# Shorter start-up: split first memory load, transpose and preparation, first weight split on the vector engine, tensor-engine warm-up matmuls

A Trainium2 kernel in raw Bass, reviewed for correctness before it was run.

## The reference

~~~python
import jax, jax.numpy as jnp
from jax import lax
import numpy as np
D_MODEL = 2048
BATCH = 1
SEQ = 256
DEPTH = 1
CHUNK = 64
Q_BLOCK = 128
MEM_LEN = 256
EPS = 1e-6
CONV_WIDTH = 1024
SHORT_CONV_K = 3
DIFF_HEADS = 8
DIFF_QK_DIM = 64
DIFF_V_DIM = 2 * DIFF_QK_DIM
DIFF_QK_WIDTH = DIFF_HEADS * 2 * DIFF_QK_DIM
DIFF_WIDTH = DIFF_HEADS * DIFF_V_DIM
CROSS_HEADS = 4
CROSS_HEAD_DIM = 256
CROSS_WIDTH = CROSS_HEADS * CROSS_HEAD_DIM
N_BRANCH = 3
D_FF = 5632
FFN_CONV_K = 3
IN_SPLITS = (CONV_WIDTH, CONV_WIDTH, CONV_WIDTH, DIFF_QK_WIDTH, DIFF_QK_WIDTH, DIFF_WIDTH, CROSS_WIDTH)
IN_WIDTH = sum(IN_SPLITS)
IN_OFFSETS = tuple(int(o) for o in np.cumsum(IN_SPLITS)[:-1])
kernel_name = "hybrid_gated_conv_diffattn_memxattn_block"
def rmsnorm(x, g):
    xf = x.astype(jnp.float32)
    y = xf * lax.rsqrt(jnp.mean(xf * xf, axis=-1, keepdims=True) + EPS)
    return (y * g.astype(jnp.float32)).astype(x.dtype)
def causal_dwconv(u, w):
    k = w.shape[0]
    return lax.conv_general_dilated(
        u, w[:, None, :].astype(u.dtype), window_strides=(1,), padding=[(k - 1, 0)],
        dimension_numbers=("NWC", "WIO", "NWC"), feature_group_count=u.shape[-1])
def short_conv_mixer(b, c, v, conv_w):
    return b * causal_dwconv(c * v, conv_w)
def diff_attention(q, k, v, lq1, lk1, lq2, lk2, g_sub, lambda_init):
    bsz, seq = q.shape[0], q.shape[1]
    n_blocks = seq // Q_BLOCK
    lam = (jnp.exp(jnp.sum(lq1.astype(jnp.float32) * lk1.astype(jnp.float32)))
           - jnp.exp(jnp.sum(lq2.astype(jnp.float32) * lk2.astype(jnp.float32)))
           + lambda_init)
    qh = q.transpose(0, 2, 3, 1, 4)
    kh = k.transpose(0, 2, 3, 1, 4)
    vh = v.transpose(0, 2, 1, 3)
    q_blocks = jnp.moveaxis(
        qh.reshape(bsz, DIFF_HEADS, 2, n_blocks, Q_BLOCK, DIFF_QK_DIM), 3, 0)
    key_chunk = jnp.arange(seq, dtype=jnp.int32) // CHUNK
    scale = DIFF_QK_DIM ** -0.5
    def block(args):
        qb, start = args
        s = jnp.einsum("bhcqd,bhckd->bhcqk", qb, kh,
                       preferred_element_type=jnp.float32) * scale
        q_chunk = (start + jnp.arange(Q_BLOCK, dtype=jnp.int32)) // CHUNK
        mask = key_chunk[None, :] <= q_chunk[:, None]
        p = jax.nn.softmax(jnp.where(mask, s, -jnp.inf), axis=-1)
        a = p[:, :, 0] - lam * p[:, :, 1]
        return jnp.einsum("bhqk,bhkd->bhqd", a.astype(vh.dtype), vh)
    starts = jnp.arange(n_blocks, dtype=jnp.int32) * Q_BLOCK
    o = lax.map(block, (q_blocks, starts))
    o = o.transpose(1, 0, 3, 2, 4).reshape(bsz, seq, DIFF_HEADS, DIFF_V_DIM)
    o = rmsnorm(o, g_sub) * (1.0 - lambda_init)
    return o.reshape(bsz, seq, DIFF_WIDTH)
def memory_cross_attention(q, mem_n, w_kv):
    bsz, seq = q.shape[0], q.shape[1]
    kv = mem_n @ w_kv
    k, v = jnp.split(kv, 2, axis=-1)
    k = k.reshape(bsz, -1, CROSS_HEADS, CROSS_HEAD_DIM)
    v = v.reshape(bsz, -1, CROSS_HEADS, CROSS_HEAD_DIM)
    s = jnp.einsum("bqhd,bkhd->bhqk", q, k, preferred_element_type=jnp.float32) * CROSS_HEAD_DIM ** -0.5
    p = jax.nn.softmax(s, axis=-1)
    o = jnp.einsum("bhqk,bkhd->bqhd", p.astype(v.dtype), v)
    return o.reshape(bsz, seq, CROSS_WIDTH)
def setup_inputs(seed: int = 0) -> dict:
    key = jax.random.key(seed)
    ks = jax.random.split(key, 26)
    def nrm(k, shape, scale):
        return jax.random.normal(k, shape, jnp.float32) * scale
    def gain(k, shape):
        return 1.0 + 0.05 * jax.random.normal(k, shape, jnp.float32)
    L, D = DEPTH, D_MODEL
    return {
        "x": nrm(ks[0], (BATCH, SEQ, D), 1.0),
        "mem": nrm(ks[1], (BATCH, MEM_LEN, D), 1.0),
        "g_mix_pre": gain(ks[2], (L, D)),
        "w_in": nrm(ks[3], (L, D, IN_WIDTH), D ** -0.5),
        "w_gate": nrm(ks[4], (L, D, N_BRANCH * D), D ** -0.5),
        "b_gate": nrm(ks[5], (L, N_BRANCH * D), 0.02),
        "conv_w": nrm(ks[6], (L, SHORT_CONV_K, CONV_WIDTH), SHORT_CONV_K ** -0.5),
        "w_conv_out": nrm(ks[7], (L, CONV_WIDTH, D), CONV_WIDTH ** -0.5),
        "lambda_q1": nrm(ks[8], (L, DIFF_QK_DIM), 0.1),
        "lambda_k1": nrm(ks[9], (L, DIFF_QK_DIM), 0.1),
        "lambda_q2": nrm(ks[10], (L, DIFF_QK_DIM), 0.1),
        "lambda_k2": nrm(ks[11], (L, DIFF_QK_DIM), 0.1),
        "g_diff_sub": gain(ks[12], (L, DIFF_V_DIM)),
        "w_diff_out": nrm(ks[13], (L, DIFF_WIDTH, D), DIFF_WIDTH ** -0.5),
        "g_mem": gain(ks[14], (L, D)),
        "w_mem_kv": nrm(ks[15], (L, D, 2 * CROSS_WIDTH), D ** -0.5),
        "w_cross_out": nrm(ks[16], (L, CROSS_WIDTH, D), CROSS_WIDTH ** -0.5),
        "w_o": nrm(ks[17], (L, D, D), D ** -0.5),
        "g_mix_post": gain(ks[18], (L, D)),
        "g_ffn_pre": gain(ks[19], (L, D)),
        "w_up": nrm(ks[20], (L, D, 2 * D_FF), D ** -0.5),
        "ffn_conv_w": nrm(ks[21], (L, FFN_CONV_K, 2 * D_FF), FFN_CONV_K ** -0.5),
        "w_down": nrm(ks[22], (L, D_FF, D), D_FF ** -0.5),
        "g_ffn_post": gain(ks[23], (L, D)),
    }
def reference(x, mem, g_mix_pre, w_in, w_gate, b_gate, conv_w, w_conv_out,
              lambda_q1, lambda_k1, lambda_q2, lambda_k2, g_diff_sub, w_diff_out,
              g_mem, w_mem_kv, w_cross_out, w_o, g_mix_post,
              g_ffn_pre, w_up, ffn_conv_w, w_down, g_ffn_post):
    bsz, seq = x.shape[0], x.shape[1]
    for l in range(DEPTH):
        lambda_init = 0.8 - 0.6 * float(np.exp(-0.3 * l))
        h = rmsnorm(x, g_mix_pre[l])
        proj = h @ w_in[l]
        cb, cc, cv, dq, dk, dv, xq = jnp.split(proj, IN_OFFSETS, axis=-1)
        y_conv = short_conv_mixer(cb, cc, cv, conv_w[l]) @ w_conv_out[l]
        y_diff = diff_attention(
            dq.reshape(bsz, seq, DIFF_HEADS, 2, DIFF_QK_DIM),
            dk.reshape(bsz, seq, DIFF_HEADS, 2, DIFF_QK_DIM),
            dv.reshape(bsz, seq, DIFF_HEADS, DIFF_V_DIM),
            lambda_q1[l], lambda_k1[l], lambda_q2[l], lambda_k2[l],
            g_diff_sub[l], lambda_init) @ w_diff_out[l]
        y_cross = memory_cross_attention(
            xq.reshape(bsz, seq, CROSS_HEADS, CROSS_HEAD_DIM),
            rmsnorm(mem, g_mem[l]), w_mem_kv[l]) @ w_cross_out[l]
        gates = jax.nn.sigmoid(h @ w_gate[l] + b_gate[l])
        g_a, g_b, g_c = jnp.split(gates, N_BRANCH, axis=-1)
        merged = g_a * y_conv + g_b * y_diff + g_c * y_cross
        x = x + rmsnorm(merged @ w_o[l], g_mix_post[l])
        h = rmsnorm(x, g_ffn_pre[l])
        u = causal_dwconv(h @ w_up[l], ffn_conv_w[l])
        gate, val = jnp.split(u, 2, axis=-1)
        x = x + rmsnorm((jax.nn.silu(gate) * val) @ w_down[l], g_ffn_post[l])
    return x
_drawn_inputs = setup_inputs
def setup_inputs(seed=0):
    import zlib
    import numpy as np
    out = dict(_drawn_inputs(seed))
    spreads = {}
    factors = {'b_gate': 8.0, 'lambda_k1': 8.0, 'lambda_q2': 8.0, 'g_mem': 8.0}
    for name, (base, spread) in spreads.items():
        noise = np.random.default_rng([zlib.crc32(name.encode()), seed]).standard_normal(out[name].shape)
        drawn = base * np.exp(spread * noise) if base else spread * noise
        out[name] = __import__('jax').numpy.asarray(drawn.astype(out[name].dtype))
    for name, factor in factors.items():
        out[name] = (out[name] * factor).astype(out[name].dtype)
    return out
~~~

## The kernel before

This version passed the check below.

Parts that the change does not touch are left out, as marked.

~~~python
from contextlib import ExitStack
import concourse.bass as bass
from concourse import mybir
F32 = mybir.dt.float32
F32R = mybir.dt.float32r
ALU = mybir.AluOpType
ACT = mybir.ActivationFunctionType
AX = mybir.AxisListType
P = 128
NT = 2
TOK = NT * P
CW = 512
BPC = CW // P
KB = 2
RING = 4
EPS = 1e-6
LAMBDA_INIT = 0.8 - 0.6 * 1.0
AHEAD = 1
def build_block_kernel(nc, x, mem, g_mix_pre, w_in, w_gate, b_gate, conv_w, w_conv_out,
                       lambda_q1, lambda_k1, lambda_q2, lambda_k2, g_diff_sub, w_diff_out,
                       g_mem, w_mem_kv, w_cross_out, w_o, g_mix_post,
                       g_ffn_pre, w_up, ffn_conv_w, w_down, g_ffn_post, out):
    D = x.shape[2]
    CONV = conv_w.shape[2]
    FF = w_down.shape[1]
    CROSS = w_cross_out.shape[1]
    DIFF = w_diff_out.shape[1]
    DH, DQK = 8, 64
    CH, CHD = 4, CROSS // 4
    DK = D // P
    HK = CONV // P
    FK = FF // P
    NCH = D // CW
    NUP = FF // CW
    GATE_OF = (0, 2, 1)
    assert x.shape[1] == TOK and mem.shape[1] == TOK and DIFF == DH * P and CONV == DIFF == CROSS
    in_cols = {"cb": 0, "cc": CONV, "cv": 2 * CONV, "dq": 3 * CONV, "dk": 4 * CONV, "dv": 5 * CONV, "xq": 6 * CONV}
    proj = [("mv", 0), ("mv", 1), ("mk", 0), ("mk", 1), ("xq", 0), ("xq", 1),
            ("cc", 0), ("cv", 0), ("cc", 1), ("cv", 1), ("cb", 0), ("cb", 1),
            ("dq", 0), ("dq", 1), ("dk", 0), ("dk", 1), ("dv", 0), ("dv", 1)]
    NP = len(proj)
    turned = [p for p in proj if p[0] in ("mk", "xq", "cv", "cb", "dq", "dk")]
    TI = {p: k for k, p in enumerate(turned)}
    X_PREP = [(1, 7), (2, 7), (3, 7), (4, 5)]
    CROSS_STEP = 7
    T_MERGE = len(turned)
    T_UP = T_MERGE + NCH
    CB = DK // KB
    OB = HK // KB
    DB = FK // KB
    DBV = -(-DB // RING) * RING
    SB = CB + OB
    N_BR = NP * CB
    N_O = N_BR + 3 * NCH * SB
    N_UP = N_O + NCH * CB
    N_DN = N_UP + 2 * NUP * CB
    E_BR = NP // 2
    E_O = E_BR + 3 * NCH
    E_UP = E_O + NCH // 2
    E_DN = E_UP + NUP
    with ExitStack() as ctx:
        def sem(name):
            return ctx.enter_context(nc.semaphore(name))
        K = 1024
        base = -(-nc.sbuf_base // 32) * 32
        CONST, CONST_SIZE = 48 * K, 3 * K + 512
        RA = CONST + CONST_SIZE
        RB = RA + 32 * K
        RD = RB + 32 * K
        RC = RD + 76 * K
        ctx.enter_context(nc.sbuf_tensor("arena", [P, (RC + 16 * K) // 4], F32))
# ... lines 72 to 86 left out
        NV = 2 * DK + 3 * HK + 1
# ... lines 88 to 148 left out
        convT = at("convT", RD + 56 * K, [P, HK, TOK])
        y_tmp = at("y_tmp", RD + 64 * K, [P, BPC, TOK])
        p_cross = at("p_cross", RD + 68 * K, [P, NT, TOK])
        p_crossT = at("p_crossT", RD + 70 * K, [P, NT, TOK])
# ... lines 153 to 169 left out
        act_lo = at("act_lo", RB + 44 * K, [P, FK, TOK], F32R)
        up_stage = at("up_stage", RB + 88 * K, [P, NT, CW])
        conv_g = at("conv_g", RB + 92 * K, [P, BPC, TOK])
        conv_v = at("conv_v", RB + 96 * K, [P, BPC, TOK])
        prod = at("prod", RB + 100 * K, [P, BPC, TOK])
        down_junk = at("down_junk", RB + 104 * K, [P, CW])
        PS = ctx.enter_context(nc.psum_tensor("PS", [P, 8, CW], F32))
        ACC = [PS[:, 0:2, :], PS[:, 2:4, :]]
        TURN = PS[:, 4:6, :].rearrange("p b (c t) -> p (b c) t", t=TOK)
        SCORE = PS[:, 6:8, :]
        SCORE_T = PS[:, 6:8, :].rearrange("p b (c t) -> p (b c) t", t=TOK)
        mem_in = [sem(f"mem_in{g}") for g in range(NCH)]
        x_in = [sem(f"x_in{g}") for g in range(NCH)]
        gmem_in, vec_in, lam_in, up_rows_in = (sem(n) for n in ("gmem_in", "vec_in", "lam_in", "up_rows_in"))
        bias_in, xres_in, gpost_in, glast_in = (sem(n) for n in ("bias_in", "xres_in", "gpost_in", "glast_in"))
        raw_in = [sem(f"raw_in{s}") for s in range(RING)]
        stream_pace = sem("stream_pace")
        norm_pace = sem("norm_pace")
        hi_ready = sem("hi_ready")
        lo_ready = sem("lo_ready")
        block_done = sem("block_done")
        evacuated = [sem("evacuated0"), sem("evacuated1")]
        ident_ready, zero_ready, const_turned, const_ready = (sem(n) for n in ("ident_ready", "zero_ready", "const_turned", "const_ready"))
        prep_turned, prep_hi, prep_lo = (sem(n) for n in ("prep_turned", "prep_hi", "prep_lo"))
        squares = sem("squares")
        rms_ready = sem("rms_ready")
        rms_mean = sem("rms_mean")
        lam_mul, lam_dot, lam_e, lam_ready = (sem(n) for n in ("lam_mul", "lam_dot", "lam_e", "lam_ready"))
        turned_done = sem("turned_done")
        turned_read = sem("turned_read")
        tap0, tap1 = sem("tap0"), sem("tap1")
        yconv_hi, yconv_lo = sem("yconv_hi"), sem("yconv_lo")
        x_scores, x_top, x_exp, x_norm, x_inv = (sem(n) for n in ("x_scores", "x_top", "x_exp", "x_norm", "x_inv"))
        x_pT, x_pT_sb, x_oT, x_hi, x_lo, x_max = (sem(n) for n in ("x_pT", "x_pT_sb", "x_oT", "x_hi", "x_lo", "x_max"))
        d_qk, d_scores, d_mask, d_max, d_top, d_exp = (sem(n) for n in ("d_qk", "d_scores", "d_mask", "d_max", "d_top", "d_exp"))
        d_inv, d_scaled, d_a, d_aT, d_aT_sb, d_o = (sem(n) for n in ("d_inv", "d_scaled", "d_a", "d_aT", "d_aT_sb", "d_o"))
# ... lines 206 to 210 left out
        block = ctx.enter_context(nc.Block())
        def cols(w, k0, c0):
            return w[0, k0 * P:(k0 + KB) * P, bass.ds(c0, CW)].rearrange("(c p) n -> p c n", p=P)
        def down_landed(j, i):
            per_chunk = len(range(i % RING, DB, RING))
            return 4 * N_DN + 16 * (j * per_chunk + i // RING + 1)
        @block.sync
        def _(sp):
            def load(n, i, w, k0, c0):
                if not isinstance(n, int) or n + i >= RING:
                    sp.wait_ge(lo_ready, n + i - RING + 1)
                    if not isinstance(n, int):
                        sp.sem_inc(stream_pace, 1)
                sp.dma_start(raw[i % RING][:], cols(w, k0, c0)).then_inc(raw_in[i % RING], 16)
            def constants():
                for dst, src in ((vec_rows[0:DK, :], g_mix_pre[0].rearrange("(b p) -> b p", p=P)),
                                 (vec_rows[DK:2 * DK, :], g_ffn_pre[0].rearrange("(b p) -> b p", p=P)),
                                 (vec_rows[2 * DK:2 * DK + 3 * HK, :], conv_w[0].rearrange("k (b p) -> (k b) p", p=P)),
                                 (vec_rows[2 * DK + 3 * HK:NV, :], g_diff_sub)):
                    sp.dma_start(dst, src).then_inc(vec_in, 16)
                sp.dma_start(up_rows[0:2 * FK, :, :], ffn_conv_w[0].rearrange("k (b p) -> b k p", p=P)).then_inc(up_rows_in, 16)
                for n, l in enumerate((lambda_q1, lambda_k1, lambda_q2, lambda_k2)):
                    sp.dma_start(lam_rows[:, n, :], l[0].partition_broadcast(P)).then_inc(lam_in, 16)
            for c, (name, half) in enumerate(proj):
                for i in range(CB):
                    if c == 0 and i < NCH:
                        sp.dma_start(mem_sb[:, :, i * CW:(i + 1) * CW],
                                     mem[0, :, i * CW:(i + 1) * CW].rearrange("(t p) n -> p t n", p=P)).then_inc(mem_in[i], 16)
                    if name == "mk":
                        load(c * CB, i, w_mem_kv, i * KB, half * CW)
                    elif name == "mv":
                        load(c * CB, i, w_mem_kv, i * KB, CROSS + half * CW)
                    else:
                        load(c * CB, i, w_in, i * KB, in_cols[name] + half * CW)
                    if c == 0 and i == NCH - 1:
                        constants()
                    if c == 0 and i >= NCH:
                        g = i - NCH
                        sp.dma_start(x_sb[:, :, g * CW:(g + 1) * CW],
                                     x[0, :, g * CW:(g + 1) * CW].rearrange("(t p) n -> p t n", p=P)).then_inc(x_in[g], 16)
            def branch_step(r, j):
                q = NCH * r + j
                n = N_BR + SB * q
                for i in range(CB):
                    load(n, i, w_gate, i * KB, GATE_OF[r] * D + j * CW)
                    if r == 1 and isinstance(j, int) and i in (5, 7):
                        t = (5, 7).index(i)
                        sp.wait_ge(block_done, N_BR + SB * NCH)
                        sp.dma_start(x_res[:, t, :], x[0, t * P:(t + 1) * P, :]).then_inc(xres_in, 16)
                    if i == 4:
                        sp.wait_ge(evacuated[0], E_BR + q)
                        if not isinstance(q, int):
                            sp.sem_inc(stream_pace, 1)
                        sp.dma_start(bias_bc[:], b_gate[0, bass.ds(GATE_OF[r] * D + j * CW, CW)].partition_broadcast(P)).then_inc(bias_in, 16)
                for i in range(OB):
                    load(n, CB + i, (w_conv_out, w_cross_out, w_diff_out)[r], i * KB, j * CW)
            for r in range(3):
                branch_step(r, 0)
                if r == 2:
                    sp.wait_ge(block_done, N_BR + SB * 2 * NCH)
                    sp.dma_start(g_post[:], g_mix_post[0, :].partition_broadcast(P)).then_inc(gpost_in, 16)
                with sp.Fori(1, NCH) as j:
                    branch_step(r, j)
            for j in range(NCH):
                for i in range(CB):
                    load(N_O + j * CB, i, w_o, i * KB, j * CW)
            with sp.Fori(0, NUP) as j:
                for i in range(CB):
                    load(N_UP + 2 * CB * j, i, w_up, i * KB, j * CW)
                for i in range(CB):
                    load(N_UP + 2 * CB * j, CB + i, w_up, i * KB, FF + j * CW)
            def down_chunk(j):
                for i in range(DB):
                    load(N_DN + DBV * j, i, w_down, i * KB, j * CW)
                    if i == 6 and isinstance(j, int):
                        sp.wait_ge(block_done, N_DN)
                        sp.dma_start(g_last[:], g_ffn_post[0, :].partition_broadcast(P)).then_inc(glast_in, 16)
            down_chunk(0)
            with sp.Fori(1, NCH) as j:
                down_chunk(j)
            for g in range(NCH):
                for t in range(NT):
                    sp.wait_ge(out_ready, NT * g + t + 1)
                    sp.dma_start(out[0, t * P:(t + 1) * P, g * CW:(g + 1) * CW],
                                 y_down[:, t, g * CW:(g + 1) * CW]).then_inc(out_stored, 16)
            sp.wait_ge(out_stored, 16 * NT * NCH)
        @block.gpsimd
        def _(pool):
            nc.gpsimd.memset(ident[:], 0.0).then_inc(zero_ready, 1)
            nc.gpsimd.memset(minus_half[:], -0.5).then_inc(zero_ready, 1)
            pool.wait_ge(zero_ready, 2)
            nc.gpsimd.affine_select(out=ident[:], in_=ident[:], compare_op=ALU.not_equal, fill=1.0, base=0,
                                    pattern=[[-1, P]], channel_multiplier=1).then_inc(ident_ready, 1)
            rms_count = [0]
            def rms(dst, sums, width):
                nc.gpsimd.tensor_scalar(mean_sq[:], sums, 1.0 / width, EPS, ALU.mult, ALU.add).then_inc(rms_mean, 1)
                rms_count[0] += 1
                pool.wait_ge(rms_mean, rms_count[0])
                nc.gpsimd.tensor_tensor(dst, mean_sq[:], minus_half[:], ALU.pow).then_inc(rms_ready, 1)
                pool.wait_ge(rms_ready, rms_count[0])
            pool.wait_ge(squares, 2)
# ... lines 312 to 335 left out
            rms(r_out[:], sq_down[:], D)
        @block.scalar
        def _(act):
            act.dma_start(gmem_rows[0:DK, :], g_mem[0].rearrange("(b p) -> b p", p=P)).then_inc(gmem_in, 16)
            act.sem_inc(down_sq, AHEAD)
            act.wait_ge(zero_ready, 2)
            nc.scalar.activation(table_warm[:], minus_half[:], ACT.Exp)
            def split(n, i, landed=None, inc=1):
                act.wait_ge(raw_in[i % RING], 4 * n + 16 * (i // RING + 1) if landed is None else landed)
                if not isinstance(n, int) or n + i >= RING:
                    act.wait_ge(block_done, n + i - RING + 1)
                nc.scalar.activation(w_hi[i % RING][:], raw[i % RING][:], ACT.Copy).then_inc(hi_ready, inc)
            def prepare(G, g, src, gains, dst):
                act.wait_ge(prep_turned, G + 1)
                for b in range(BPC):
                    last = nc.scalar.activation(dst[:, BPC * g + b, :], src[:, b, :], ACT.Copy,
                                                scale=gains[:, BPC * g + b:BPC * g + b + 1])
                    if b % KB == KB - 1:
                        last.then_inc(prep_hi, 1)
            def row_squares(n, src, dst, t):
                if n:
                    act.wait_ge(squares, n)
                nc.scalar.activation(junk_wide[:], src[:, t, :], ACT.Square, accum_out=dst[:, t:t + 1]).then_inc(squares, 1)
            def evacuate(c, n_end, dst, scale):
                act.wait_ge(block_done, n_end)
                for t in range(NT):
                    last = nc.scalar.activation(dst[:, t, :], ACC[c % 2][:, t, :], ACT.Copy, scale=scale[:, t:t + 1])
                last.then_inc(evacuated[c % 2], 1)
            def after_projection(c):
# ... lines 365 to 371 left out
                if name == "mv":
                    evacuate(c, n_end, mv_tok[:, :, s], r_mem)
                elif name == "dv":
                    evacuate(c, n_end, v_tok[:, :, s], r_x)
                elif name == "cc":
                    if half:
                        act.wait_ge(evacuated[(c - 1) % 2], (c - 1) // 2 + 1)
                    evacuate(c, n_end, cc_sb, r_x)
                elif name != "cv":
                    if TI[proj[c]]:
                        act.wait_ge(turned_done, TI[proj[c]])
                    evacuate(c, n_end, stage, r_mem if name == "mk" else r_x)
            def first_tap(k, dst, taps):
                act.wait_ge(turned_done, k + 1)
                for b in range(BPC):
                    last = nc.scalar.activation(dst[:, b, :], TURN[:, b, :], ACT.Copy, scale=taps[b])
                last.then_inc(tap0, 1)
            def cross_exp(h):
                act.wait_ge(x_top, h + 1)
                for t in range(NT):
                    last = nc.scalar.activation(p_cross[:, t, :], PS[:, 6, t * TOK:(t + 1) * TOK], ACT.Exp,
                                                bias=neg_top[:, 0, t:t + 1], scale=CHD ** -0.5,
                                                accum_out=psum_e[:, 0, t:t + 1])
                last.then_inc(x_exp, 1)
            act.wait_ge(const_ready, 1)
            prepare(0, 0, TURN, gmem_v, memT_hi)
            for c, (name, half) in enumerate(proj):
                for i in range(CB):
                    split(c * CB, i)
                    if i == 3 and c:
                        after_projection(c - 1)
                    if c == 0 and i in (1, 3, 5):
                        g = (i + 1) // 2
                        prepare(g, g, (TURN, SCORE_T)[g % 2], gmem_v, memT_hi)
                    if c == 0 and i >= 6:
                        row_squares(i - 6, mem_sb, sq_mem, i - 6)
                    if (c, i) in X_PREP:
                        g = X_PREP.index((c, i))
                        if g == 0:
                            act.wait_ge(const_ready, 3)
                        prepare(NCH + g, g, SCORE_T, g_pre_v, hT_hi)
                    if c == 1 and i in (4, 5):
                        if i == 4:
# ... lines 415 to 420 left out
                    if i == 5 and c and proj[c - 1][0] == "cv":
                        hp = proj[c - 1][1]
                        first_tap(TI[proj[c - 1]], convT[:, BPC * hp:BPC * (hp + 1), :],
                                  [taps_v[:, 2 * HK + BPC * hp + b:2 * HK + BPC * hp + b + 1] for b in range(BPC)])
                    if i == 6 and c and proj[c - 1][0] == "cb":
                        hp = proj[c - 1][1]
                        act.wait_ge(turned_read, TI[proj[c - 1]] + 1)
                        nc.scalar.activation(y_conv_hi[:, BPC * hp:BPC * (hp + 1), :], y_tmp[:], ACT.Copy).then_inc(yconv_hi, 1)
                    h = c - CROSS_STEP
                    if 0 <= h < CH:
# ... lines 431 to 439 left out
            def merge_hi(j):
                act.wait_ge(turned_done, T_MERGE + j + 1)
                nc.scalar.activation(mixT_hi[:, bass.ds(BPC * j, BPC), :], TURN, ACT.Copy, scale=0.5).then_inc(mix_hi, 1)
            def branch_step(r, j, jp):
                q = NCH * r + j
# ... lines 445 to 495 left out
            def up_evacuate(k, n_end, parity):
# ... lines 497 to 500 left out
                last.then_inc(evacuated[parity], 1)
            def up_first_tap(k, dst, blk):
                act.wait_ge(turned_done, k + 1)
                for b in range(BPC):
                    last = nc.scalar.activation(dst[:, b, :], TURN[:, b, :], ACT.Copy, scale=up_taps[:, 2, bass.ds(blk + b, 1)])
                last.then_inc(tap0, 1)
            def value_done(j, i):
# ... lines 508 to 512 left out
                if i == 7:
                    act.wait_ge(prod_done, AHEAD + j + 1)
                    nc.scalar.activation(act_hi[:, bass.ds(BPC * j, BPC), :], prod[:], ACT.Copy).then_inc(act_hi_done, 1)
            def up_step(j, jp):
                n = N_UP + 2 * CB * j
                for i in range(CB):
# ... lines 519 to 521 left out
                    elif i == 2:
                        mix_squares(NCH - 1)
                        for g in range(NCH):
                            prepare(2 * NCH + g, g, (SCORE_T, TURN)[g % 2], g_ffn_v, h2_hi)
                        for t in range(NT):
                            act.wait_ge(mix_sq, NT * NCH + t)
# ... lines 528 to 530 left out
                for i in range(CB):
                    split(n, CB + i)
                    if i == 3:
                        if jp is None:
                            act.wait_ge(rms_ready, 4)
                        up_evacuate(T_UP + 2 * j, n + CB, 0)
                    if i == 5:
                        if jp is not None:
                            act.wait_ge(prod_done, AHEAD + j)
                        up_first_tap(T_UP + 2 * j, conv_g, BPC * j)
                    if i == 6:
                        act.wait_ge(turned_read, T_UP + 2 * j + 1)
# ... lines 543 to 552 left out
            def down_chunk(j, jp):
                for i in range(DB):
                    split(N_DN + DBV * j, i, down_landed(j, i), 1 if i < DB - 1 else 1 + DBV - DB)
                    if jp is None:
                        value_done(NUP - 1, i)
                    elif i == 3:
                        down_squares(jp)
            down_chunk(0, None)
            with act.Fori(1, NCH) as j:
                down_chunk(j, j - 1)
            down_squares(NCH - 1)
        @block.vector
        def _(dve):
            def split(n, i, inc=1):
                dve.wait_ge(hi_ready, n + i + 1)
                nc.vector.tensor_tensor(w_lo[i % RING][:], raw[i % RING][:], w_hi[i % RING][:].bitcast(F32),
                                        ALU.subtract).then_inc(lo_ready, inc)
            def prepare(G, g, src, gains, hi, lo):
                for b in range(BPC):
                    kb = BPC * g + b
                    if b % KB == 0:
                        dve.wait_ge(prep_hi, 2 * G + b // KB + 1)
                    last = nc.vector.scalar_tensor_tensor(out=lo[:, kb, :], in0=src[:, b, :], scalar=gains[:, kb:kb + 1],
                                                          in1=hi[:, kb, :].bitcast(F32), op0=ALU.mult, op1=ALU.subtract)
                    if b % KB == KB - 1:
                        last.then_inc(prep_lo, 1)
            dve.sem_inc(prod_done, AHEAD)
            dve.sem_inc(act_lo_done, AHEAD)
            dve.wait_ge(const_turned, 1)
            nc.vector.tensor_copy(gmem_v[:], PS[:, 0, 0:DK]).then_inc(const_ready, 1)
            dve.wait_ge(const_ready, 1)
            prepare(0, 0, TURN, gmem_v, memT_hi, memT_lo)
            def constants():
                dve.wait_ge(const_turned, 2)
                nc.vector.tensor_copy(vecs[:], PS[:, 2, 0:NV]).then_inc(const_ready, 1)
                nc.vector.tensor_copy(up_taps[:], PS[:, 3, 0:6 * FK].rearrange("p (k b) -> p k b", k=3)).then_inc(const_ready, 1)
                dve.wait_ge(const_ready, 3)
                nc.vector.tensor_scalar(g_sub[:], vecs[:, NV - 1:NV], 1.0 - LAMBDA_INIT, None, ALU.mult).then_inc(const_ready, 1)
                dve.wait_ge(lam_in, 64)
                nc.vector.tensor_tensor(lam_prod[:], lam_rows[:, 0:4:2, :], lam_rows[:, 1:4:2, :], ALU.mult).then_inc(lam_mul, 1)
                dve.wait_ge(lam_mul, 1)
                nc.vector.tensor_reduce(lam_dots[:], lam_prod[:], AX.X, ALU.add).then_inc(lam_dot, 1)
            def turned_conv(k, dst, taps):
                dve.wait_ge(tap0, conv_count(k) + 1)
                for b in range(BPC):
                    last = nc.vector.scalar_tensor_tensor(out=dst[:, b, 1:TOK], in0=TURN[:, b, 0:TOK - 1], scalar=taps(1, b),
                                                          in1=dst[:, b, 1:TOK], op0=ALU.mult, op1=ALU.add)
                last.then_inc(tap1, 1)
                dve.wait_ge(tap1, conv_count(k) + 1)
                for b in range(BPC):
                    last = nc.vector.scalar_tensor_tensor(out=dst[:, b, 2:TOK], in0=TURN[:, b, 0:TOK - 2], scalar=taps(0, b),
                                                          in1=dst[:, b, 2:TOK], op0=ALU.mult, op1=ALU.add)
                last.then_inc(turned_read, 1)
            def conv_count(k):
# ... lines 607 to 609 left out
            def after_projection(c, i):
                name, half = proj[c]
                k = TI.get(proj[c])
                s = slice(half * BPC, (half + 1) * BPC)
                if i == 3 and name == "cv":
                    dve.wait_ge(turned_done, k)
# ... lines 616 to 621 left out
                if i == 5 and name == "cv":
                    turned_conv(k, convT[:, s, :], lambda m, b: taps_v[:, m * HK + half * BPC + b:m * HK + half * BPC + b + 1])
                if i == 5 and name in ("mk", "xq", "dq", "dk"):
                    dve.wait_ge(turned_done, k + 1)
                    dst = {"mk": mkT, "xq": xqT, "dq": qT, "dk": kT}[name]
                    nc.vector.tensor_copy(dst[:, s, :], TURN).then_inc(turned_read, 1)
                if i == 5 and name == "cb":
                    dve.wait_ge(turned_done, k + 1)
                    if half == 0:
                        dve.wait_ge(turned_read, TI[("cv", 1)] + 1)
                    else:
                        dve.wait_ge(yconv_lo, 1)
                    nc.vector.tensor_tensor(y_tmp[:], TURN, convT[:, s, :], ALU.mult).then_inc(turned_read, 1)
                if i == 6 and name == "cb":
                    dve.wait_ge(yconv_hi, half + 1)
                    nc.vector.tensor_tensor(y_conv_lo[:, s, :], y_tmp[:], y_conv_hi[:, s, :].bitcast(F32),
                                            ALU.subtract).then_inc(yconv_lo, 1)
            for c, (name, half) in enumerate(proj):
                for i in range(CB):
                    split(c * CB, i)
                    if c:
                        after_projection(c - 1, i)
                    if c == 0 and i in (1, 3, 5):
                        g = (i + 1) // 2
                        prepare(g, g, (TURN, SCORE_T)[g % 2], gmem_v, memT_hi, memT_lo)
                    if c == 1 and i == 0:
                        constants()
                    if (c, i) in X_PREP:
                        g = X_PREP.index((c, i))
                        prepare(NCH + g, g, SCORE_T, g_pre_v, hT_hi, hT_lo)
                    if c == 2 and i == 0:
                        dve.wait_ge(lam_e, 1)
# ... lines 654 to 676 left out
            def gate_product(r, jp, q_prev):
# ... lines 678 to 680 left out
                for t in range(NT):
                    dst = merged[:, t, bass.ds(jp * CW, CW)] if first else gated[:, t, :]
                    last = nc.vector.scalar_tensor_tensor(out=dst, in0=gate_tanh[:, t, :], scalar=1.0, in1=ACC[1][:, t, :],
                                                          op0=ALU.add, op1=ALU.mult)
                last.then_inc(evacuated[1], 1)
                if not first:
                    dve.wait_ge(evacuated[1], E_BR + q_prev + 1)
                    m = merged[:, :, bass.ds(jp * CW, CW)]
                    if r == 2:
                        dve.wait_ge(turned_done, T_MERGE + jp)
                    nc.vector.tensor_tensor(m if r == 1 else stage[:], m, gated[:], ALU.add).then_inc(gated_sum, 1)
                    dve.wait_ge(gated_sum, q_prev - NCH + 1)
            def merge_lo(j):
# ... lines 694 to 775 left out
            def value_done(j, i):
# ... lines 777 to 783 left out
                if i == 7:
                    dve.wait_ge(act_hi_done, j + 1)
                    nc.vector.tensor_tensor(act_lo[:, bass.ds(BPC * j, BPC), :], prod[:],
                                            act_hi[:, bass.ds(BPC * j, BPC), :].bitcast(F32), ALU.subtract).then_inc(act_lo_done, 1)
            def new_x():
                dve.wait_ge(mix_sq, NT * NCH)
# ... lines 790 to 828 left out
            def down_chunk(j, jp):
                for i in range(DB):
                    split(N_DN + DBV * j, i, 1 if i < DB - 1 else 1 + DBV - DB)
                    if jp is None:
                        value_done(NUP - 1, i)
                    elif i == 3:
                        down_out(jp)
            down_chunk(0, None)
# ... lines 837 to 844 left out
            for g in range(NCH):
                s = slice(g * CW, (g + 1) * CW)
                for t in range(NT):
                    nc.vector.scalar_tensor_tensor(out=y_down[:, t, s], in0=y_down[:, t, s], scalar=r_out[:, t:t + 1],
                                                   in1=x_res[:, t, s], op0=ALU.mult, op1=ALU.add).then_inc(out_ready, 1)
        @block.tensor
        def _(pe):
            def multiply(n, i, nblk, hi, lo, acc, inc=1):
                pe.wait_ge(lo_ready, n + i + 1)
                for c in range(KB):
                    k = KB * i + c
                    first, last_k = k == 0, k == KB * nblk - 1
                    for t in range(NT):
                        s = slice(t * P, (t + 1) * P)
                        o = acc(t)
                        a_hi, a_lo, b_hi, b_lo = hi[:, k, s], lo[:, k, s], w_hi[i % RING][:, c, :], w_lo[i % RING][:, c, :]
                        nc.tensor.matmul(o, a_hi, b_hi, start=first, stop=False)
                        nc.tensor.matmul(o, a_hi, b_lo, start=False, stop=False)
                        last = nc.tensor.matmul(o, a_lo, b_hi, start=False, stop=last_k)
                last.then_inc(block_done, inc)
            def turn(src, dst, signal):
                for t in range(NT):
                    for b in range(BPC):
                        last = nc.tensor.transpose(dst[:, b, t * P:(t + 1) * P], src[:, t, b * P:(b + 1) * P], ident[:])
                last.then_inc(signal, 1)
            pe.wait_ge(ident_ready, 1)
            pe.wait_ge(gmem_in, 16)
            nc.tensor.transpose(PS[:, 0, 0:DK], gmem_rows[0:DK, :], ident[0:DK, 0:DK]).then_inc(const_turned, 1)
            def turn_memory(g):
                if g >= 2:
                    pe.wait_ge(prep_lo, 2 * (g - 1))
                pe.wait_ge(mem_in[g], 16)
                turn(mem_sb[:, :, g * CW:(g + 1) * CW], (TURN, SCORE_T)[g % 2], prep_turned)
            def turn_constants():
                pe.wait_ge(vec_in, 64)
                pe.wait_ge(up_rows_in, 16)
                nc.tensor.transpose(PS[:, 2, 0:NV], vec_rows[0:NV, :], ident[0:NV, 0:NV])
                for k in range(3):
                    last = nc.tensor.transpose(PS[:, 3, k * 2 * FK:(k + 1) * 2 * FK], up_rows[0:2 * FK, k, :], ident[0:2 * FK, 0:2 * FK])
                last.then_inc(const_turned, 1)
            turn_memory(0)
            turn_memory(1)
            pe.wait_ge(const_ready, 1)
            for c, (name, half) in enumerate(proj):
                acc = ACC[c % 2]
                if c >= 2:
                    pe.wait_ge(evacuated[c % 2], c // 2)
                elif c == 1:
                    pe.wait_ge(const_ready, 3)
                on_mem = name in ("mk", "mv")
                for i in range(CB):
                    if c == 0 or c == NCH:
                        pe.wait_ge(prep_lo, (0 if c == 0 else 2 * NCH) + i + 1)
                    multiply(c * CB, i, CB, memT_hi if on_mem else hT_hi, memT_lo if on_mem else hT_lo, lambda t: acc[:, t, :])
                    if i == 1 and c and proj[c - 1] in TI:
                        k = TI[proj[c - 1]]
                        pe.wait_ge(evacuated[(c - 1) % 2], (c - 1) // 2 + 1)
                        if k:
                            pe.wait_ge(turned_read, k)
                        turn(stage, TURN, turned_done)
                    if c == 0 and i in (0, 2):
                        turn_memory(2 + i // 2)
                    if c == 0 and i == CB - 1:
                        turn_constants()
                    if (c, i + 4) in X_PREP:
                        g = X_PREP.index((c, i + 4))
                        pe.wait_ge(x_in[g], 16)
                        pe.wait_ge(prep_lo, 2 * (NCH + g))
                        turn(x_sb[:, :, g * CW:(g + 1) * CW], SCORE_T, prep_turned)
                    h = c - CROSS_STEP
                    if 0 <= h < CH:
                        if i == 0:
# ... lines 917 to 919 left out
                            for t in range(NT):
                                for kk in range(2):
                                    last = nc.tensor.matmul(PS[:, 6, t * TOK:(t + 1) * TOK], xqT[:, 2 * h + kk, t * P:(t + 1) * P],
                                                            mkT[:, 2 * h + kk, :], start=kk == 0, stop=kk == 1)
                            last.then_inc(x_scores, 1)
                        if i == 3:
                            pe.wait_ge(x_norm, h + 1)
                            for kb in range(NT):
                                for t in range(NT):
                                    last = nc.tensor.transpose(PS[:, 7, kb * TOK + t * P:kb * TOK + (t + 1) * P],
                                                               p_cross[:, t, kb * P:(kb + 1) * P], ident[:])
                            last.then_inc(x_pT, 1)
# ... lines 932 to 943 left out
            def branch_step(r, j, jp):
# ... lines 945 to 947 left out
                for i in range(SB):
# ... lines 949 to 958 left out
                    if r < 2:
# ... lines 960 to 971 left out
                        if i == 4:
# ... lines 973 to 977 left out
                            nc.tensor.matmul(PS[:, 5, P:2 * P], a_diffT[:, P:2 * P], v0, start=True, stop=False)
                            nc.tensor.matmul(PS[:, 5, P:2 * P], a_diffT[:, 2 * P:3 * P], v1, start=False, stop=True).then_inc(d_o, 1)
                        if i == 7:
                            pe.wait_ge(d_on, q + 1)
                            for t in range(NT):
                                last = nc.tensor.transpose(PS[:, 4, t * P:(t + 1) * P], o_diff[:, t, :], ident[:])
                            last.then_inc(d_oT, 1)
            def multiply_out(n, i, hi, lo):
                pe.wait_ge(lo_ready, n + i + 1)
                for c in range(KB):
# ... lines 988 to 999 left out
            for c in range(NCH):
                acc = ACC[c % 2]
                pe.wait_ge(evacuated[c % 2], E_O + c // 2)
                for i in range(CB):
# ... lines 1004 to 1006 left out
                    if i == 1 and c == 0:
                        turn_merged(T_MERGE + NCH - 1)
            def up_turn(k, parity, count):
                pe.wait_ge(evacuated[parity], count)
                pe.wait_ge(turned_read, k)
                turn(up_stage, TURN, turned_done)
# ... lines 1013 to 1048 left out
_INS = ['x', 'mem', 'g_mix_pre', 'w_in', 'w_gate', 'b_gate', 'conv_w', 'w_conv_out', 'lambda_q1', 'lambda_k1',
        'lambda_q2', 'lambda_k2', 'g_diff_sub', 'w_diff_out', 'g_mem', 'w_mem_kv', 'w_cross_out', 'w_o',
        'g_mix_post', 'g_ffn_pre', 'w_up', 'ffn_conv_w', 'w_down', 'g_ffn_post']
def kernel(**inputs):
# ... lines 1053 to 1058 left out
    for name in _INS:
        a = _np.ascontiguousarray(inputs[name])
        arrays[f"in_{name}_dram"] = a
        args.append(nc.dram_tensor(f"in_{name}_dram", a.shape, _mybir.dt.from_np(a.dtype), kind="ExternalInput").ap())
    out = nc.dram_tensor("out_0_dram", inputs["x"].shape, _mybir.dt.float32, kind="ExternalOutput").ap()
# ... lines 1064 to 1067 left out
~~~

## The change

The change brings the first projection matmul forward. The first memory columns are loaded, transposed and scaled in two halves, so work on blocks 0 and 1 starts before the rest of the first chunk has landed. The vector engine takes over the high/low split of the first weight block while the scalar engine prepares the activations. Spare matmuls on the identity keep the tensor engine busy during the waits, so that its clock is up when the real stream begins.

~~~diff
--- before.py
+++ after.py
@@ -15,8 +15,9 @@
 RING = 4
 EPS = 1e-6
 LAMBDA_INIT = 0.8 - 0.6 * 1.0
 AHEAD = 1
+WARM = 6
 def build_block_kernel(nc, x, mem, g_mix_pre, w_in, w_gate, b_gate, conv_w, w_conv_out,
                        lambda_q1, lambda_k1, lambda_q2, lambda_k2, g_diff_sub, w_diff_out,
                        g_mem, w_mem_kv, w_cross_out, w_o, g_mix_post,
                        g_ffn_pre, w_up, ffn_conv_w, w_down, g_ffn_post, out):
@@ -178,8 +179,9 @@
         TURN = PS[:, 4:6, :].rearrange("p b (c t) -> p (b c) t", t=TOK)
         SCORE = PS[:, 6:8, :]
         SCORE_T = PS[:, 6:8, :].rearrange("p b (c t) -> p (b c) t", t=TOK)
         mem_in = [sem(f"mem_in{g}") for g in range(NCH)]
+        mem_first = sem("mem_first")
         x_in = [sem(f"x_in{g}") for g in range(NCH)]
         gmem_in, vec_in, lam_in, up_rows_in = (sem(n) for n in ("gmem_in", "vec_in", "lam_in", "up_rows_in"))
         bias_in, xres_in, gpost_in, glast_in = (sem(n) for n in ("bias_in", "xres_in", "gpost_in", "glast_in"))
         raw_in = [sem(f"raw_in{s}") for s in range(RING)]
@@ -189,8 +191,10 @@
         lo_ready = sem("lo_ready")
         block_done = sem("block_done")
         evacuated = [sem("evacuated0"), sem("evacuated1")]
         ident_ready, zero_ready, const_turned, const_ready = (sem(n) for n in ("ident_ready", "zero_ready", "const_turned", "const_ready"))
+        first_turned = sem("first_turned")
+        first_hi = sem("first_hi")
         prep_turned, prep_hi, prep_lo = (sem(n) for n in ("prep_turned", "prep_hi", "prep_lo"))
         squares = sem("squares")
         rms_ready = sem("rms_ready")
         rms_mean = sem("rms_mean")
@@ -221,8 +225,10 @@
                     sp.wait_ge(lo_ready, n + i - RING + 1)
                     if not isinstance(n, int):
                         sp.sem_inc(stream_pace, 1)
                 sp.dma_start(raw[i % RING][:], cols(w, k0, c0)).then_inc(raw_in[i % RING], 16)
+            def mem_columns(c0, c1, landed):
+                sp.dma_start(mem_sb[:, :, c0:c1], mem[0, :, c0:c1].rearrange("(t p) n -> p t n", p=P)).then_inc(landed, 16)
             def constants():
                 for dst, src in ((vec_rows[0:DK, :], g_mix_pre[0].rearrange("(b p) -> b p", p=P)),
                                  (vec_rows[DK:2 * DK, :], g_ffn_pre[0].rearrange("(b p) -> b p", p=P)),
                                  (vec_rows[2 * DK:2 * DK + 3 * HK, :], conv_w[0].rearrange("k (b p) -> (k b) p", p=P)),
@@ -232,17 +238,20 @@
                 for n, l in enumerate((lambda_q1, lambda_k1, lambda_q2, lambda_k2)):
                     sp.dma_start(lam_rows[:, n, :], l[0].partition_broadcast(P)).then_inc(lam_in, 16)
             for c, (name, half) in enumerate(proj):
                 for i in range(CB):
-                    if c == 0 and i < NCH:
-                        sp.dma_start(mem_sb[:, :, i * CW:(i + 1) * CW],
-                                     mem[0, :, i * CW:(i + 1) * CW].rearrange("(t p) n -> p t n", p=P)).then_inc(mem_in[i], 16)
+                    if c == 0 and i == 0:
+                        mem_columns(0, KB * P, mem_first)
+                    elif c == 0 and i < NCH:
+                        mem_columns(i * CW, (i + 1) * CW, mem_in[i])
                     if name == "mk":
                         load(c * CB, i, w_mem_kv, i * KB, half * CW)
                     elif name == "mv":
                         load(c * CB, i, w_mem_kv, i * KB, CROSS + half * CW)
                     else:
                         load(c * CB, i, w_in, i * KB, in_cols[name] + half * CW)
+                    if c == 0 and i == 0:
+                        mem_columns(KB * P, CW, mem_in[0])
                     if c == 0 and i == NCH - 1:
                         constants()
                     if c == 0 and i >= NCH:
                         g = i - NCH
@@ -344,11 +353,14 @@
                 act.wait_ge(raw_in[i % RING], 4 * n + 16 * (i // RING + 1) if landed is None else landed)
                 if not isinstance(n, int) or n + i >= RING:
                     act.wait_ge(block_done, n + i - RING + 1)
                 nc.scalar.activation(w_hi[i % RING][:], raw[i % RING][:], ACT.Copy).then_inc(hi_ready, inc)
-            def prepare(G, g, src, gains, dst):
-                act.wait_ge(prep_turned, G + 1)
-                for b in range(BPC):
+            def prepare(G, g, src, gains, dst, blocks=range(BPC)):
+                if blocks[0] == 0 and G == 0:
+                    act.wait_ge(first_turned, 1)
+                else:
+                    act.wait_ge(prep_turned, G + 1)
+                for b in blocks:
                     last = nc.scalar.activation(dst[:, BPC * g + b, :], src[:, b, :], ACT.Copy,
                                                 scale=gains[:, BPC * g + b:BPC * g + b + 1])
                     if b % KB == KB - 1:
                         last.then_inc(prep_hi, 1)
@@ -393,12 +405,15 @@
                                                 bias=neg_top[:, 0, t:t + 1], scale=CHD ** -0.5,
                                                 accum_out=psum_e[:, 0, t:t + 1])
                 last.then_inc(x_exp, 1)
             act.wait_ge(const_ready, 1)
-            prepare(0, 0, TURN, gmem_v, memT_hi)
+            prepare(0, 0, TURN, gmem_v, memT_hi, range(KB))
             for c, (name, half) in enumerate(proj):
                 for i in range(CB):
-                    split(c * CB, i)
+                    if c == 0 and i == 1:
+                        prepare(0, 0, TURN, gmem_v, memT_hi, range(KB, BPC))
+                    if c or i:
+                        split(c * CB, i)
                     if i == 3 and c:
                         after_projection(c - 1)
                     if c == 0 and i in (1, 3, 5):
                         g = (i + 1) // 2
@@ -566,10 +581,10 @@
             def split(n, i, inc=1):
                 dve.wait_ge(hi_ready, n + i + 1)
                 nc.vector.tensor_tensor(w_lo[i % RING][:], raw[i % RING][:], w_hi[i % RING][:].bitcast(F32),
                                         ALU.subtract).then_inc(lo_ready, inc)
-            def prepare(G, g, src, gains, hi, lo):
-                for b in range(BPC):
+            def prepare(G, g, src, gains, hi, lo, blocks=range(BPC)):
+                for b in blocks:
                     kb = BPC * g + b
                     if b % KB == 0:
                         dve.wait_ge(prep_hi, 2 * G + b // KB + 1)
                     last = nc.vector.scalar_tensor_tensor(out=lo[:, kb, :], in0=src[:, b, :], scalar=gains[:, kb:kb + 1],
@@ -579,10 +594,14 @@
             dve.sem_inc(prod_done, AHEAD)
             dve.sem_inc(act_lo_done, AHEAD)
             dve.wait_ge(const_turned, 1)
             nc.vector.tensor_copy(gmem_v[:], PS[:, 0, 0:DK]).then_inc(const_ready, 1)
+            dve.wait_ge(raw_in[0], 16)
+            nc.vector.tensor_copy(w_hi[0][:], raw[0][:]).then_inc(hi_ready, 1)
+            split(0, 0)
             dve.wait_ge(const_ready, 1)
-            prepare(0, 0, TURN, gmem_v, memT_hi, memT_lo)
+            prepare(0, 0, TURN, gmem_v, memT_hi, memT_lo, range(KB))
+            prepare(0, 0, TURN, gmem_v, memT_hi, memT_lo, range(KB, BPC))
             def constants():
                 dve.wait_ge(const_turned, 2)
                 nc.vector.tensor_copy(vecs[:], PS[:, 2, 0:NV]).then_inc(const_ready, 1)
                 nc.vector.tensor_copy(up_taps[:], PS[:, 3, 0:6 * FK].rearrange("p (k b) -> p k b", k=3)).then_inc(const_ready, 1)
@@ -637,9 +656,10 @@
                     nc.vector.tensor_tensor(y_conv_lo[:, s, :], y_tmp[:], y_conv_hi[:, s, :].bitcast(F32),
                                             ALU.subtract).then_inc(yconv_lo, 1)
             for c, (name, half) in enumerate(proj):
                 for i in range(CB):
-                    split(c * CB, i)
+                    if c or i:
+                        split(c * CB, i)
                     if c:
                         after_projection(c - 1, i)
                     if c == 0 and i in (1, 3, 5):
                         g = (i + 1) // 2
@@ -861,14 +881,18 @@
                         nc.tensor.matmul(o, a_hi, b_hi, start=first, stop=False)
                         nc.tensor.matmul(o, a_hi, b_lo, start=False, stop=False)
                         last = nc.tensor.matmul(o, a_lo, b_hi, start=False, stop=last_k)
                 last.then_inc(block_done, inc)
-            def turn(src, dst, signal):
+            def warm(count):
+                for _ in range(count):
+                    nc.tensor.matmul(PS[:, 3, 0:P], ident[:], ident[:], start=True, stop=True)
+            def turn(src, dst, signal, blocks=range(BPC)):
                 for t in range(NT):
-                    for b in range(BPC):
+                    for b in blocks:
                         last = nc.tensor.transpose(dst[:, b, t * P:(t + 1) * P], src[:, t, b * P:(b + 1) * P], ident[:])
                 last.then_inc(signal, 1)
             pe.wait_ge(ident_ready, 1)
+            warm(WARM)
             pe.wait_ge(gmem_in, 16)
             nc.tensor.transpose(PS[:, 0, 0:DK], gmem_rows[0:DK, :], ident[0:DK, 0:DK]).then_inc(const_turned, 1)
             def turn_memory(g):
                 if g >= 2:
@@ -881,9 +905,13 @@
                 nc.tensor.transpose(PS[:, 2, 0:NV], vec_rows[0:NV, :], ident[0:NV, 0:NV])
                 for k in range(3):
                     last = nc.tensor.transpose(PS[:, 3, k * 2 * FK:(k + 1) * 2 * FK], up_rows[0:2 * FK, k, :], ident[0:2 * FK, 0:2 * FK])
                 last.then_inc(const_turned, 1)
-            turn_memory(0)
+            pe.wait_ge(mem_first, 16)
+            turn(mem_sb[:, :, 0:CW], TURN, first_turned, range(KB))
+            pe.wait_ge(mem_in[0], 16)
+            turn(mem_sb[:, :, 0:CW], TURN, prep_turned, range(KB, BPC))
+            warm(WARM)
             turn_memory(1)
             pe.wait_ge(const_ready, 1)
             for c, (name, half) in enumerate(proj):
                 acc = ACC[c % 2]
~~~

## The check

The check is the build for the chip, then a run in the instruction-level simulator with its race detector on. The run must end, and the outputs must be finite and agree with the reference within bounds. The ways it can end:

A. it passes
B. a data race: two accesses to the same memory (SBUF, PSUM or DRAM) that nothing orders, a PSUM bank conflict among them
C. a semaphore race: a wait that different increments can meet, or an increment or clear that is not ordered with a wait and can change what the wait sees
D. deadlock or hang: instructions wait on each other for ever, whether the build finds the cycle, the simulator stops, or the run times out
E. NaN or inf turns up in an output or on the way
F. wrong values: finite, but they differ from the reference by more than the check allows
G. a read of memory that was never written or still holds another tile's data, or an access out of bounds
H. the build refuses the kernel: no space, an operand or instruction that the hardware rules do not allow, or a check of the builder such as low-precision accumulation
I. the chip stops the program with an error

## The review, before the run

**Split load of `mem_sb`.** Columns 0–255 signal `mem_first` and columns 256–511 signal `mem_in[0]`. The tensor engine waits for each before turning that half, and `prep_turned` comes after both. ACT's later `row_squares` over all of `mem_sb` therefore stays ordered through PE. Safe.

**TURN halves.** With `t=TOK`, blocks 0 and 1 fill bank 4, and blocks 2 and 3 fill bank 5. ACT reads blocks 0–1 after `first_turned`, while PE may be writing blocks 2–3. These are different banks, so the PSUM collision rule in the Trainium skill's "PSUM — Partial Sum Buffer" page is respected. `turn_memory(2)` rewrites TURN only after `prep_lo >= 2`. Safe.

**`prep_hi` and `prep_lo` counts.** Increments come at b=1 and b=3, on ACT and on DVE alike, giving 2 for chunk 0 as before. PE `multiply(0, 0)` needs `prep_lo >= 1` and reads k=0,1. `multiply(0, 1)` needs 2. Safe.

**Warm-up matmuls.** They write `PS[:, 3, 0:P]` after `ident_ready`. Nobody reads bank 3 before `turn_constants` rewrites it on the same engine, and the `up_taps` copy waits for `const_turned` 2. Each uses `start=True, stop=True`, so no group stays open. Safe.

**Deadlock.** DVE now waits on `raw_in[0]` before preparing, but that DMA has no precondition. ACT's first half needs `const_ready` 1, which DVE gives before that wait. No cycle.

**Ring reuse.** Load 4 into `raw[0]` needs `lo_ready >= 1`, after DVE's copy and subtraction. ACT rewrites `w_hi[0]` only after `block_done >= 1`. Safe.

**Numerics.** `tensor_copy` into the F32R `w_hi[0]` should round as the ACT copy did. If it rounded differently, the subtraction would still take the remainder from what was stored. Small risk.

**`hi_ready`, the least trusted place.** Before the change ACT alone incremented it, so each value meant precisely one set of finished splits. Now DVE makes the first increment:

`nc.vector.tensor_copy(w_hi[0][:], raw[0][:]).then_inc(hi_ready, 1)`

It then enters `split(0, 0)`, which runs `dve.wait_ge(hi_ready, n + i + 1)`, that is `hi_ready >= 1`. ACT skips split 0, so its own first increment comes from `split(0, 1)`.

What ACT passes before that increment, besides `zero_ready` from Pool's memsets:
- `const_ready >= 1`, which DVE raises before it even waits for `raw_in[0]`.
- `first_turned` and `prep_turned >= 1`, raised by PE, which has waited only for `ident_ready`, the gmem DMA and the memory DMAs.
- `raw_in[1] >= 16`, a DMA.
- No `block_done` wait, because 1 < RING.

Nothing in that list follows DVE's copy. Both increments take the semaphore by 1 and are unordered. If `raw[1]` lands before `raw[0]`, ACT can raise `hi_ready` to 1 while DVE has not written `w_hi[0]`. DVE's wait for 1 is then met by the wrong increment. The Trainium skill's "DMA: Bandwidth & Descriptors" page says completion is not FIFO per issuing engine, so issue order on SP does not close this.

The wait exists to order DVE's copy before DVE's subtraction. The kernel uses such same-engine waits elsewhere, for example `const_ready` after the `gmem_v` copy. Likely timing is benign, since `raw[0]` is issued well ahead of `raw[1]`, so values would probably be right. A detector that works by order, not by luck of timing, should still object to two unordered increments and a wait on the value between them.

`first_hi` is declared and never used. A private semaphore for this copy would have separated the two signals. The later wait for 2 needs both increments in its count.

Chances: A 14%, B 7%, C 71%, D 2%, E 1%, F 2%, G 1%, H 2%, I 0%.

Forecast: C

## The result

The version failed with a semaphore race.

~~~text
SemaphoreRace: Activation (I-1468) increments semaphore 123:hi_ready from 1 to 2 and is not ordered after DVE (I-3214)'s wait for it >= 1, which can be met by DVE (I-3212) (incremented it to 1) and also by this update: on hardware the wait may pass after either.
~~~

## The repair

A later version passed the same check. Against the failing version:

~~~diff
--- before.py
+++ after.py
@@ -341,18 +341,19 @@
             rms(r_mix[:], sq_mix[:], D)
             pool.wait_ge(h2_sq, 1)
             rms(r_h2[:], sq_h2[:], D)
             pool.wait_ge(down_sum, 1)
             rms(r_out[:], sq_down[:], D)
         @block.scalar
         def _(act):
             act.dma_start(gmem_rows[0:DK, :], g_mem[0].rearrange("(b p) -> b p", p=P)).then_inc(gmem_in, 16)
             act.sem_inc(down_sq, AHEAD)
+            act.sem_inc(hi_ready, 1)
             act.wait_ge(zero_ready, 2)
             nc.scalar.activation(table_warm[:], minus_half[:], ACT.Exp)
             def split(n, i, landed=None, inc=1):
                 act.wait_ge(raw_in[i % RING], 4 * n + 16 * (i // RING + 1) if landed is None else landed)
                 if not isinstance(n, int) or n + i >= RING:
                     act.wait_ge(block_done, n + i - RING + 1)
                 nc.scalar.activation(w_hi[i % RING][:], raw[i % RING][:], ACT.Copy).then_inc(hi_ready, inc)
             def prepare(G, g, src, gains, dst, blocks=range(BPC)):
                 if blocks[0] == 0 and G == 0:
@@ -590,20 +591,21 @@
                     last = nc.vector.scalar_tensor_tensor(out=lo[:, kb, :], in0=src[:, b, :], scalar=gains[:, kb:kb + 1],
                                                           in1=hi[:, kb, :].bitcast(F32), op0=ALU.mult, op1=ALU.subtract)
                     if b % KB == KB - 1:
                         last.then_inc(prep_lo, 1)
             dve.sem_inc(prod_done, AHEAD)
             dve.sem_inc(act_lo_done, AHEAD)
             dve.wait_ge(const_turned, 1)
             nc.vector.tensor_copy(gmem_v[:], PS[:, 0, 0:DK]).then_inc(const_ready, 1)
             dve.wait_ge(raw_in[0], 16)
-            nc.vector.tensor_copy(w_hi[0][:], raw[0][:]).then_inc(hi_ready, 1)
-            split(0, 0)
+            nc.vector.tensor_copy(w_hi[0][:], raw[0][:]).then_inc(first_hi, 1)
+            dve.wait_ge(first_hi, 1)
+            nc.vector.tensor_tensor(w_lo[0][:], raw[0][:], w_hi[0][:].bitcast(F32), ALU.subtract).then_inc(lo_ready, 1)
             dve.wait_ge(const_ready, 1)
             prepare(0, 0, TURN, gmem_v, memT_hi, memT_lo, range(KB))
             prepare(0, 0, TURN, gmem_v, memT_hi, memT_lo, range(KB, BPC))
             def constants():
                 dve.wait_ge(const_turned, 2)
                 nc.vector.tensor_copy(vecs[:], PS[:, 2, 0:NV]).then_inc(const_ready, 1)
                 nc.vector.tensor_copy(up_taps[:], PS[:, 3, 0:6 * FK].rearrange("p (k b) -> p k b", k=3)).then_inc(const_ready, 1)
                 dve.wait_ge(const_ready, 3)
                 nc.vector.tensor_scalar(g_sub[:], vecs[:, NV - 1:NV], 1.0 - LAMBDA_INIT, None, ALU.mult).then_inc(const_ready, 1)
~~~

## Which parts matter

Each of these was run through the same check:

- only the part of the repair at lines 350 to 350 (from `act.wait_ge(zero_ready, 2)`) of the failing version: failed with a semaphore race ("SemaphoreRace: DVE (I-3215) waits for semaphore $123 hi_ready >= 1, which can be met by Activation (I-1458) (incremented it to 1) and also by DVE (I-3213) (incremented it to 2): on hardware the wait may pass after either.")
- only the part of the repair at lines 599 to 600 (from `nc.vector.tensor_copy(w_hi[0][:], raw[0][:]).then_inc(hi_ready, 1)`) of the failing version: deadlocked ("DeadlockException: Deadlock detected! / simulate(): machine quiescent with 30 timeline(s) still parked — deadlock: /   core 0 I-1432: parked on SemWait { wait: SyncWait { sync_type: semaphore, id: 173, ant_name: Some("d_sq"), wait_mode: sem_ge_reg, wait_value: None, wait_reg: Some("Pool_tmp_1429") }, receive_overhead_ns: 8 }")

## Why

**The fault.** `hi_ready` is a count that the vector engine's `split` reads at n + i + 1 as "the high parts up to this one are written". Before the change ACT alone raised it, in program order, so each value named one set of finished splits. The change gives the semaphore a second producer.

DVE now makes one increment itself and then waits on the same semaphore:

`nc.vector.tensor_copy(w_hi[0][:], raw[0][:]).then_inc(hi_ready, 1)`
`split(0, 0)`

The first line of that `split` is `dve.wait_ge(hi_ready, n + i + 1)`, here `hi_ready >= 1`. ACT skips its own split 0 through `if c or i:`, so its first increment of `hi_ready` comes from `split(0, 1)`.

Before that increment ACT waits for `zero_ready`, `const_ready`, `first_turned`, `prep_turned` and `raw_in[1]`. DVE raises `const_ready` to 1 before it waits for `raw_in[0]`, and Pool, PE and the DMAs raise the others without needing DVE's copy. There is no `block_done` wait, because 1 is less than RING. So nothing places ACT's increment after DVE's wait.

In the run DVE came first, taking the count from 0 to 1, and ACT took it from 1 to 2. The message says just this: ACT's update is not ordered after DVE's wait for 1, and could have met that wait in place of DVE's own. I-3212 is the `tensor_copy`, the only increment of `hi_ready` in the printed DVE code. I-1468 is ACT's first increment, since the only one before it was DVE's.

**The repair.** It has two halves, and the runs of the parts show that both are needed.

- DVE's copy signals `first_hi`, DVE waits for that, and the subtraction is written out in place of `split(0, 0)`. The wait can now be met by the copy alone. `first_hi` was already declared in the failing version.
- `act.sem_inc(hi_ready, 1)` supplies the count for the skipped split 0. ACT is again the only producer, and `split(0, 1)` still waits for 2.

The credit alone leaves DVE's increment and its wait for 1 in place. The run reports the same kind of race, with ACT taking the count to 1 and DVE to 2.

The private semaphore alone leaves `hi_ready` one short for the rest of the kernel. Where ACT's increments are 1, which is all but the last split of each down chunk, DVE's split i then waits until ACT has finished split i + 1. In code order, ACT runs split i, then any waits of its own, then split i + 1; DVE waits at its split i before all its later work. If ACT, between those two splits, needs something that follows DVE's split i, the two wait on each other. The run deadlocked, with a Pool wait on `d_sq` among those parked. The lines around `d_sq` are left out, so the exact cycle is not settled.

This is a cure and not only silence. A real wait still stands between the copy and the subtraction. The early value 1 misleads nobody, because no printed wait asks for `hi_ready >= 1` any longer, and DVE, the only printed waiter on `hi_ready`, has by then waited for `first_hi`. PE still reads `w_hi[0]` only after `lo_ready`, which follows the subtraction.

The split memory load, the two-part `prepare` and `turn`, and the `warm` matmuls have nothing to do with the fault. The repair leaves them as they were, and the repaired version passes.

## On a chip

It could do harm in an ordering that the run did not show: if ACT's increment arrives first, DVE's wait can pass before its own copy is complete, and the subtraction may read stale data in `w_hi[0]` and write a wrong `w_lo[0]`. The Trainium skill's "VectorE: DVE Perf Modes" page supports this, since it measured stale same-engine reads when no semaphore stood between two consecutive vector instructions; its cases were a `[P, 1]` operand and a copy of a tile's tail, not a read of a whole tile. In the run DVE's increment came first, and no chip run is shown.

## The review in hindsight

The review forecast C and named the faulty lines. The deciding step was to list what ACT passes before its first increment and to find that "Nothing in that list follows DVE's copy." It did not let the likely timing settle the matter, and it also noticed that `first_hi` was declared and unused.

Its remark on a remedy is true but incomplete: "A private semaphore for this copy would have separated the two signals." By itself that change deadlocked in the run of that part. The review touched on the reason when it wrote that "The later wait for 2 needs both increments": the target of that wait counts both. Taking DVE's increment away leaves every later `n + i + 1` wait one short, but for that at the last split of each down chunk, unless the missing count is added.

Its scenario was also narrower than need be. `raw[1]` need not land before `raw[0]`; it is enough that ACT's split 1 completes before DVE's copy does.

## What to carry to other kernels

When a change moves one item of a counted stream to another engine, check every wait on that stream's semaphore: a count with two unordered producers may no longer say which work is done. The repair here gave the moved item its own semaphore and also restored its count on the original producer, since later waits still include it. A count given in advance does not show that the moved item is done, so check that every reader of that item is ordered after it by the new semaphore or by something that follows it. Here each half alone failed, one with a race and the other with a deadlock.
